# A change to a kernel

A Trainium2 kernel in Tile. Each change is traced through the code before it is run; then its result is given, and at the end why.

## The inputs

From the reference program:

~~~python
D_MODEL = 1024
BATCH = 1
SEQ = 256
DEPTH = 2
GRID_W = 64
CTX_LEN = 256
N_MOD = 9
D_FF = 2816
GLA_HEADS = 4
GLA_DK = 64
GLA_DV = 128
GLA_GATE_RANK = 16
GLA_TAU = 16.0
GLA_CHUNK = 64
FOURIER_GROUPS = 4
FOURIER_CH = 128
MLA_HEADS = 8
MLA_NOPE = 64
MLA_ROPE = 32
MLA_V = 64
MLA_Q_RANK = 384
MLA_KV_RANK = 256
ROPE_BASE = 10000.0
Q_BLOCK = 128
N_BRANCH = 3
BRANCH_W = 512
EPS = 1e-6
IN_SPLIT = (
    ('gla_q', GLA_HEADS * GLA_DK),
    ('gla_k', GLA_HEADS * GLA_DK),
    ('gla_v', GLA_HEADS * GLA_DV),
    ('gla_g', GLA_HEADS * GLA_DV),
    ('gla_a_f', GLA_GATE_RANK),
    ('gla_a_b', GLA_GATE_RANK),
    ('fourier', FOURIER_GROUPS * FOURIER_CH),
    ('mla_cq', MLA_Q_RANK),
    ('mla_ckv', MLA_KV_RANK),
    ('mla_kr', MLA_ROPE),
    ('gates', N_BRANCH * D_MODEL),
)
D_IN = sum(s for _, s in IN_SPLIT)
kernel_name = 'hybrid_gla_fnet_mla_macaron'
_drawn_inputs = setup_inputs
def setup_inputs(seed: int = 0) -> dict:
    key = jax.random.key(seed)
    ks = jax.random.split(key, 21)
    L, D = DEPTH, D_MODEL
    def nrm(k, shape, scale=1.0):
        return scale * jax.random.normal(k, shape, jnp.float32)
    return {
        'x': nrm(ks[0], (BATCH, SEQ, D)),
        'c': nrm(ks[1], (BATCH, D)),
        'ctx': nrm(ks[2], (BATCH, CTX_LEN, D)),
        'c_ctx': nrm(ks[3], (D,)),
        'w_mod': nrm(ks[4], (L, D, N_MOD * D), 0.5 * D ** -0.5),
        'b_mod': nrm(ks[5], (L, N_MOD * D), 0.01),
        'norm_pre': 1.0 + nrm(ks[6], (L, 3, D), 0.02),
        'norm_post': 1.0 + nrm(ks[7], (L, 3, D), 0.02),
        'ffn_w_gate': nrm(ks[8], (L, 2, D, D_FF), D ** -0.5),
        'ffn_w_up': nrm(ks[9], (L, 2, D, D_FF), D ** -0.5),
        'ffn_w_down': nrm(ks[10], (L, 2, D_FF, D), D_FF ** -0.5),
        'w_in': nrm(ks[11], (L, D, D_IN), D ** -0.5),
        'gla_w_decay': nrm(ks[12], (L, 2, GLA_GATE_RANK, GLA_HEADS * GLA_DK), GLA_GATE_RANK ** -0.5),
        'gla_b_decay': nrm(ks[13], (L, 2, GLA_HEADS * GLA_DK), 0.01),
        'gla_norm': 1.0 + nrm(ks[14], (L, GLA_DV), 0.02),
        'mla_q_norm': 1.0 + nrm(ks[15], (L, MLA_Q_RANK), 0.02),
        'mla_w_uq': nrm(ks[16], (L, MLA_Q_RANK, MLA_HEADS * (MLA_NOPE + MLA_ROPE)), MLA_Q_RANK ** -0.5),
        'mla_kv_norm': 1.0 + nrm(ks[17], (L, MLA_KV_RANK), 0.02),
        'mla_w_ukv': nrm(ks[18], (L, MLA_KV_RANK, MLA_HEADS * (MLA_NOPE + MLA_V)), MLA_KV_RANK ** -0.5),
        'w_branch': nrm(ks[19], (L, N_BRANCH, BRANCH_W, D), BRANCH_W ** -0.5),
        'w_out': nrm(ks[20], (L, D, D), D ** -0.5),
    }
def setup_inputs(seed=0):
    import zlib
    import numpy as np
    out = dict(_drawn_inputs(seed))
    spreads = {}
    factors = {'b_mod': 2.719,
     'norm_pre': 3.586,
     'norm_post': 5.411,
     'gla_b_decay': 8.0,
     'gla_norm': 8.0,
     'mla_q_norm': 8.0,
     'mla_kv_norm': 8.0}
    for name, (base, spread) in spreads.items():
        noise = np.random.default_rng([zlib.crc32(name.encode()), seed]).standard_normal(out[name].shape)
        drawn = base * np.exp(spread * noise) if base else spread * noise
        out[name] = jnp.asarray(drawn.astype(out[name].dtype))
    for name, factor in factors.items():
        out[name] = (out[name] * factor).astype(out[name].dtype)
    return out
~~~

## The kernel

This version passes the check below. Parts that the changes do not touch are left out, as marked.

~~~python
from contextlib import ExitStack
import numpy as np
import concourse.bass as bass
import concourse.tile as tile
from concourse import mybir
F32 = mybir.dt.float32
F32R = mybir.dt.float32r
U32 = mybir.dt.uint32
AF = mybir.ActivationFunctionType
ALU = mybir.AluOpType
AX = mybir.AxisListType
PSUM = bass.MemoryType.PSUM
L = 2
D = 1024
NT = 8
FM = 22
M0 = 3
EPS = 1e-6
TAU = 1.0 / 16.0
SM = 96.0 ** -0.5
UNIT = 1024
SUB = 512
RAW_BUFS = 4
FIRST_BUFS = 4
C_BUFS = 37
SUB_AHEAD = 8, 9
PER = 5
PER_ATT = 4
HOLD_D, HOLD_O = 6, 8
V_PRE, V_POST, V_BMOD, V_GLAN, V_QN, V_KVN, V_BDEC, NV = 0, 48, 96, 240, 242, 248, 252, 260
C_ID, C_ONE, C_R, C_MASK, C_MH, C_32, NC_ = 0, 128, 256, 384, 544, 548, 549
X_, K_, V_, G_, CKV_, CQ_, FO_, GA_ = 0, 1, 5, 9, 13, 15, 18, 22
ORDER = ((0, 1, 2), (1, 0, 3))
SEAM = {mybir.EngineType.PE, mybir.EngineType.DVE, mybir.EngineType.Activation, mybir.EngineType.Pool}
DFT = (0, 128, 256, 385, 512, 641)
N_DFT = DFT[-1]
class _Nil:
    def __getattr__(self, _):
        return self
    def __call__(self, *a, **k):
        return self
    def __getitem__(self, _):
        return self
    def __enter__(self):
        return self
    def __exit__(self, *a):
        return False
class Stream:
    def __init__(self, k, order=None):
        self.k, self.order, self.dry = k, order, order is None
        self.seen = []
        self.cur = None
        if self.dry:
            return
        self.subs = []
        self.unit_subs = []
        for u, (key, n, raw) in enumerate(order):
            ids = []
            if raw:
                ids.append(len(self.subs))
                self.subs.append((u, 0, n, True))
            else:
                h = n if n <= SUB else ((n // 128 + 1) // 2) * 128
                for o in range(0, n, h):
                    ids.append(len(self.subs))
                    self.subs.append((u, o, min(h, n - o), False))
            self.unit_subs.append(ids)
        self.dma = 0
        self.held = [], []
        self.raw_t = {}
        self.left = [len(s) for s in self.unit_subs]
        self.done_units = 0
        self.split = 0
        self.parts = {}
        self.u = -1
        self.s = -1
    def _done(self, u):
        self.left[u] -= 1
        if self.left[u] == 0:
            self.raw_t.pop(u)
    def load(self):
        k = self.k
        if self.dry:
            return
        key, n, _ = self.order[self.dma]
        first = key[0] == "wm0"
        t = k.c([n], f"raw{self.dma}") if first else k.raw_p.tile([128, n], F32, tag="raw", name=f"raw{self.dma}")
        self.held[first].append(self.dma)
        k.nc.sync.dma_start(t, k.src(key))
        self.raw_t[self.dma] = t
        self.dma += 1
    def pump(self):
        k, nc = self.k, self.k.nc
        moved = True
        while moved:
            moved = False
            while self.dma < len(self.order):
                first = self.order[self.dma][0][0] == "wm0"
                n = FIRST_BUFS if first else RAW_BUFS
                if len(self.held[first]) >= n and self.left[self.held[first][-n]]:
                    break
                self.load()
                moved = True
            while self.split < len(self.subs):
                u, o, n, raw = self.subs[self.split]
                if raw:
                    self.split += 1
                    moved = True
                    continue
                if self.split > self.s + k.ahead or u >= self.dma:
                    break
                t = k.c([2, n], f"w{self.split}", F32R)
                hi, lo = t[:, 0, :], t[:, 1, :]
                w = self.raw_t[u][:, o:o + n]
                nc.scalar.copy(hi, w)
                nc.vector.tensor_tensor(lo, w, hi.bitcast(F32), ALU.subtract)
                self.parts[self.split] = (hi, lo, n)
                self._done(u)
                self.split += 1
                moved = True
    def unit(self, key, n, raw=False):
        if self.dry:
            self.seen.append((key, n, raw))
            return _Nil()
        self.u += 1
        assert self.order[self.u] == (key, n, raw), (self.order[self.u], key, n)
        self.cur = None
        if raw:
            self.s += 1
            self.pump()
            return self.raw_t[self.u]
        self.pos = SUB
        self.cur = (None, None, 0)
    def raw_done(self):
        if not self.dry:
            self._done(self.u)
    def next(self, n=128):
        if self.dry:
            return _Nil(), _Nil()
        hi, lo, size = self.cur
        if hi is None or self.pos >= size:
            if self.cur[0] is not None:
                self.parts.pop(self.s)
            self.s += 1
            self.pump()
            hi, lo, size = self.cur = self.parts[self.s]
            self.pos = 0
        p = self.pos
        self.pos += n
        assert self.pos <= size
        return hi[:, p:p + n], lo[:, p:p + n]
class K:
    def __init__(self, nc, tc, io, order=None):
        self.nc, self.tc, self.io = nc, tc, io
        self.dry = order is None
        self.W = Stream(self, order)
    def src(self, key):
        name, idx, a, b = key
        ap = self.io[name][idx]
        return ap if a is None else ap[:, a:b]
    def pools(self, ctx):
        P = lambda **k: ctx.enter_context(self.tc.tile_pool(**k))
        self.const = P(name="const", bufs=1)
        self.raw_p = P(name="raw", bufs=RAW_BUFS)
        self.c_p = P(name="c", bufs=C_BUFS)
        self.f_p = P(name="f", bufs=3)
        self.s_p = P(name="s", bufs=7)
        self.t_p = P(name="t", bufs=3)
        self.v_p = P(name="v", bufs=6)
        self.dram_p = P(name="rows", bufs=2, space=bass.MemoryType.DRAM)
        self.mm_p = P(name="mm", bufs=3, space=PSUM)
        self.aux_p = P(name="aux", bufs=5, space=PSUM)
    def c(self, shape, name, dt=F32):
        return self.c_p.tile([128] + list(shape), dt, tag="c", name=name)
    def rows(self, n, name, dt=F32):
        ts = [self.c([min(2, n - j), 512], f"{name}{j}", dt) for j in range(0, n, 2)]
        return [ts[j // 2][:, j % 2, :] for j in range(n)]
    def split_rows(self, n, name):
        return [self.rows(n, name + w, F32R) for w in "hl"]
    def s(self, name, shape=(512,), dt=F32):
        return self.s_p.tile([128] + list(shape), dt, tag="s", name=name)
    def f(self, name, shape):
        return self.f_p.tile([128] + list(shape), F32, tag="f", name=name)
    def t(self, name, n=256):
        return self.t_p.tile([128, n], F32, tag="t", name=name)
    def v(self, name, n):
        return self.v_p.tile([128, n], F32, tag=f"v{n}", name=name)
    def mm(self, name):
        return self.mm_p.tile([128, 512], F32, tag="mm", name=name)
    def aux(self, name, shape=(512,)):
        return self.aux_p.tile([128] + list(shape), F32, tag="aux", name=name)
    def setup(self):
        nc, c = self.nc, self.const
        self.cond = c.tile([128, NT, 32], F32, name="cond")
        self.cst = c.tile([128, NC_], F32, name="cst")
        self.vec = c.tile([128, NV], F32, name="vec")
        self.wdec = c.tile([64, 2, 256], F32, name="wdec")
        self.x = c.tile([128, 4, D], F32, name="x")
        self.sink = c.tile([128, D], F32, name="sink")
        nc.scalar.dma_start(self.cond, self.io["cond"])
        for j in range(4):
            nc.sync.dma_start(self.x[:, j, :], self.io["x"][j])
        nc.scalar.dma_start(self.cst, self.io["cst"])
        nc.scalar.dma_start(self.vec, self.io["vec"])
        nc.scalar.activation(self.cond, self.cond, AF.Silu)
        self.ident = self.cst[:, C_ID:C_ID + 128]
        self.ones = self.cst[:, C_ONE:C_ONE + 128]
        self.modv = [[None] * 9 for _ in range(L)]
    def setup_late(self):
        nc = self.nc
        nc.scalar.dma_start(self.wdec, self.io["wdec"])
        self.gnh = self.const.tile([128, L], F32, name="gnh")
        nc.vector.tensor_scalar(self.gnh, self.vec[:, V_GLAN:V_GLAN + L], 0.5, None, ALU.mult)
        self.cond_rows()
    def cond_rows(self):
        nc = self.nc
        self.cbc = [self.c([1024], f"cbc{r}") for r in range(2)]
        for r in range(2):
            nc.scalar.dma_start(self.cbc[r], self.io["crow"][r:r + 1, :].broadcast_to([128, 1024]))
            nc.scalar.activation(self.cbc[r], self.cbc[r], AF.Silu)
        self.junk = self.c([1024], "junk")
    def mod_finish(self, l, i, m, ts=slice(0, NT)):
        nc = self.nc
        n = ts.stop - ts.start
        o = V_BMOD + (l * 9 + i) * NT
        mt = m[:, ts, :]
        vb = lambda o: self.vec[:, o + ts.start:o + ts.stop].unsqueeze(2).broadcast_to([128, n, 2])
        nc.vector.tensor_tensor(mt, mt, vb(o), ALU.add)
        which, part = divmod(i, 3)
        g = (l * 3 + which) * NT
        if part == 1:
            nc.vector.scalar_tensor_tensor(mt, mt, 1.0, vb(V_PRE + g), ALU.add, ALU.mult)
        elif part == 2:
            nc.vector.scalar_tensor_tensor(mt, mt, 1.0 if which == 1 else 0.5, vb(V_POST + g), ALU.mult, ALU.mult)
    def mod_tile(self, name):
        m = self.const.tile([128, 32], F32, name=name)
        self.nc.gpsimd.memset(m, 0.0)
        return m, m.rearrange("p (r t) -> p t r", r=2)[:, 0:NT, :]
    def mod_chunk(self, l, i):
        nc = self.nc
        whole, m = self.mod_tile(f"m{l}_{i}")
        rs = [1] if l == L - 1 and i > 4 else [0, 1]
        for t in range(NT):
            w = self.W.unit(("wmod", (l, i, t), None, None), 1024, raw=True)
            for r in rs:
                nc.vector.scalar_tensor_tensor(w if r else self.junk, w, 1.0, self.cbc[r], ALU.mult, ALU.mult,
                                               accum_out=m[:, t, r:r + 1])
            self.W.raw_done()
            if t < NT - 1:
                yield
        self.mod_finish(l, i, m)
        self.modv[l][i] = m
        if i % 3 == 2:
            rows = self.dram_p.tile([32, 128], F32, tag="rows", name=f"rows{l}_{i}")
            tr = self.t("rowt", 32)
            nc.vector.transpose(tr, whole)
            nc.sync.dma_start(rows.rearrange("c (b q) -> b c q", q=32), tr)
            self.rows_of[l, i] = rows
    def gate_rows(self, l, i, rs):
        rows = self.rows_of[l, i]
        out = {}
        for r in rs:
            out[r] = self.c([D], f"gr{r}")
            row = rows[16 * r:16 * r + NT, :].rearrange("t q -> (t q)").unsqueeze(0)
            self.nc.sync.dma_start(out[r], row.broadcast_to([128, D]))
        return out
    def first_mod(self, t, m2, ps):
        nc = self.nc
        ps = ps[:, 64 * t:64 * t + 64]
        for u in range(2):
            w = self.W.unit(("wm0", (t, u), None, None), 1024, raw=True)
            for k4 in range(4):
                kt = 4 * u + k4
                for g in range(4):
                    o = 256 * k4 + 64 * g
                    nc.tensor.matmul(ps[32 * g:32 * g + 32, :], lhsT=self.cond[:, kt, :], rhs=w[:, o:o + 64],
                                     start=kt == 0, stop=kt == NT - 1)
            self.W.raw_done()
        tr = self.t("modt", 64)
        nc.vector.transpose(tr, ps)
        tr = tr.rearrange("p (a r) -> p a r", r=32)
        for a in range(2):
            nc.vector.tensor_copy(m2[a][:, t, :], tr[:, a, 0:2])
            self.mod_finish(0, a, m2[a], slice(t, t + 1))
    def start(self):
        nc = self.nc
        self.new_h("h00")
        mps = self.aux("mod")
        m2 = [self.mod_tile(f"m0_{a}")[1] for a in range(2)]
        self.modv[0][0:2] = m2
        ss, v, r = self.v("xs", 4), self.v("xv", 4), self.v("xr", 4)
        for j in range(4):
            xj = self.x[:, j, :]
            if j % 2:
                nc.vector.scalar_tensor_tensor(self.c([D], "xsq"), xj, 1.0 / D, xj, ALU.mult, ALU.mult, accum_out=ss[:, j:j + 1])
            else:
                nc.scalar.activation(self.sink, xj, AF.Square, scale=D ** -0.5, accum_out=ss[:, j:j + 1])
        nc.vector.tensor_scalar(v, ss, EPS, None, ALU.add)
        nc.gpsimd.tensor_tensor(r, v, self.cst[:, C_MH:C_MH + 4], ALU.pow)
        self.first_mod(0, m2, mps)
        nt = [self.c([2, 512], f"nt{u}") for u in range(4)]
        for hf in range(2):
            ns = []
            for j in (2 * hf, 2 * hf + 1):
                ns.append(self.c([D], f"n{j}"))
                if j % 2:
                    nc.vector.tensor_scalar(ns[-1], self.x[:, j, :], r[:, j:j + 1], None, ALU.mult)
                else:
                    nc.scalar.activation(ns[-1], self.x[:, j, :], AF.Copy, scale=r[:, j:j + 1])
            for u, p in enumerate(self.turned(ns)):
                (nc.scalar.copy if u % 2 else nc.vector.tensor_copy)(nt[u][:, :, 256 * hf:256 * hf + 256], p)
        pg = [self.mm("pg") for _ in range(M0)]
        pu = [self.aux("pu") for _ in range(M0)]
        for t in range(NT):
            if t:
                self.first_mod(t, m2, mps)
            for hf in range(2):
                self.pre_tile(0, 0, hf, t, nt[t // 2][:, t % 2, 256 * hf:256 * hf + 256])
            self.W.unit(("wgu0", (t,), None, None), M0 * 256)
            for m in range(M0):
                for p in (pg[m], pu[m]):
                    hi, lo = self.W.next()
                    self.acc(p, hi, lo, self.hi[t], self.lo[t], t == 0, t == NT - 1)
            if t == 3:
                self.setup_late()
        return list(zip(pg, pu))
    def rstd(self, sqs, invd, name):
        return self.rstd_of(self.sums(sqs, name), invd, name)
    def sums(self, sqs, name, n=256):
        nc = self.nc
        cps = self.aux(name + "c")
        for c in range(n // 128):
            for i, sq in enumerate(sqs):
                nc.tensor.matmul(cps[:, c:c + 1], lhsT=sq[:, 128 * c:128 * c + 128], rhs=self.ones[:, 0:1],
                                 start=i == 0, stop=i == len(sqs) - 1)
        return cps[:, 0:n // 128]
    def rstd_of(self, sums, invd, name):
        nc = self.nc
        nb = sums.shape[1] if not self.dry else 0
        v = self.v(name + "v", nb)
        nc.vector.tensor_scalar(v, sums, invd, EPS, ALU.mult, ALU.add)
        r = self.v(name + "r", nb)
        nc.gpsimd.tensor_tensor(r, v, self.cst[:, C_MH:C_MH + nb], ALU.pow)
        bc = self.aux(name + "b")
        for c in range(nb):
            nc.tensor.matmul(bc[:, 128 * c:128 * c + 128], lhsT=r[:, c:c + 1].broadcast_to([128, 128]), rhs=self.ident,
                             start=True, stop=True)
        return bc[:, 0:128 * nb]
    def new_h(self, name):
        self.hi, self.lo = self.split_rows(NT, name)
    def turned(self, ns):
        out = [self.aux("pt", (2, 256)) for _ in range(4)]
        for j, n in enumerate(ns):
            self.turn_tile(out, j, n)
        return out
    def turn_tile(self, out, j, n):
        for t in range(NT):
            self.nc.tensor.transpose(out[t // 2][:, t % 2, 128 * j:128 * j + 128], n[:, 128 * t:128 * t + 128], self.ident)
    def pre_tile(self, l, which, hf, t, n):
        nc = self.nc
        sl = slice(256 * hf, 256 * hf + 256)
        A, B = self.modv[l][3 * which + 1][:, t, hf:hf + 1], self.modv[l][3 * which][:, t, hf:hf + 1]
        tmp = self.t("pnt")
        hi, lo = self.hi[t][:, sl], self.lo[t][:, sl]
        nc.scalar.activation(hi, n, AF.Identity, bias=B, scale=A)
        if t % 2 == 0:
            nc.vector.tensor_scalar(tmp, n, A, B, ALU.mult, ALU.add)
            nc.vector.tensor_tensor(lo, tmp, hi.bitcast(F32), ALU.subtract)
        else:
            nc.scalar.activation(tmp, n, AF.Identity, bias=B, scale=A)
            nc.gpsimd.tensor_tensor(lo, tmp, hi.bitcast(F32), ALU.subtract)
    def mean_eps(self, sa, sb):
        v = self.v("nv", 1)
        self.nc.vector.scalar_tensor_tensor(v, sa, EPS, sb, ALU.add, ALU.add)
        return v
    def root(self, v):
        r = self.v("nr", 1)
        self.nc.gpsimd.tensor_tensor(r, v, self.cst[:, C_MH:C_MH + 1], ALU.pow)
        return r
    def residual(self, j, r, out):
        nc = self.nc
        sx = self.v("sx", 2)
        for h in range(2):
            sl = slice(512 * h, 512 * h + 512)
            xj = self.x[:, j, sl]
            nc.vector.scalar_tensor_tensor(xj, self.y[j][:, sl], r, xj, ALU.mult, ALU.add)
            if out:
                nc.sync.dma_start(self.io["out"][j - 2][:, sl], xj)
            else:
                nc.scalar.activation(self.sink[:, sl], xj, AF.Square, scale=D ** -0.5, accum_out=sx[:, h:h + 1])
        return sx
    def normed_x(self, j, r):
        n = self.c([D], f"n{j}")
        self.nc.vector.tensor_scalar(n, self.x[:, j, :], r, None, ALU.mult)
        return n
    def acc(self, ps, hi, lo, rhi, rlo, first, last):
        nc = self.nc
        nc.tensor.matmul(ps, lhsT=hi, rhs=rhi, start=first, stop=False)
        nc.tensor.matmul(ps, lhsT=lo, rhs=rhi, start=False, stop=False)
        nc.tensor.matmul(ps, lhsT=hi, rhs=rlo, start=False, stop=last)
    def dense(self, key, rhi, rlo, t0, name):
        ps = self.mm(name)
        nk = len(rhi)
        self.W.unit(key, nk * 128)
        for kt in range(nk):
            hi, lo = self.W.next()
            self.acc(ps[:, t0:512], hi, lo, rhi[kt][:, t0:512], rlo[kt][:, t0:512], kt == 0, kt == nk - 1)
        return ps
    def dense_pair(self, keys, t0, names):
        if t0:
            self.late()
            return [self.dense(k, self.hi, self.lo, t0, n) for k, n in zip(keys, names)]
        out, blocks = [], []
        for key, n in zip(keys, names):
            self.W.unit(key, 1024)
            blocks.append([self.W.next() for _ in range(NT)])
            out.append((self.aux if len(out) > 2 else self.mm)(n))
        for hf in range(2):
            sl = slice(256 * hf, 256 * hf + 256)
            for kt in range(NT):
                for ps, bl in zip(out, blocks):
                    hi, lo = bl[kt]
                    self.acc(ps[:, sl], hi, lo, self.hi[kt][:, sl], self.lo[kt][:, sl], kt == 0, kt == NT - 1)
                if hf == 0 and kt == NT - 4:
                    self.late()
        return out
    def halves(self, t0):
        return range(t0 // 256, 2)
    def down(self, key, ahi, alo, t0, gate, name, nxt, hold):
        nc = self.nc
        n = len(ahi)
        tiles = range(t0 // 128, 4)
        y = self.y = {j: self.c([D], f"{name}y{j}") for j in tiles}
        ss = {j: self.v(f"ss{j}", 2) for j in tiles}
        g = None
        def mul(ps, kt, w, j):
            sl = slice(128 * j, 128 * j + 128)
            hi, lo = ahi[kt][:, sl], alo[kt][:, sl]
            nc.tensor.matmul(ps, lhsT=hi, rhs=w[0], start=kt == 0, stop=False)
            nc.tensor.matmul(ps, lhsT=hi, rhs=w[1], start=False, stop=False)
            nc.tensor.matmul(ps, lhsT=lo, rhs=w[0], start=False, stop=kt == n - 1)
        def evac(ps, j, h):
            sl = slice(512 * h, 512 * h + 512)
            nc.scalar.activation(self.sink[:, sl], ps, AF.Square, scale=D ** -0.5, accum_out=ss[j][:, h:h + 1])
            nc.vector.tensor_tensor(y[j][:, sl], ps, g[j // 2][:, sl], ALU.mult)
        for h in range(2):
            ps = {j: (self.mm if h and j < 3 else self.aux)(name) for j in tiles}
            held = []
            for kt in range(n):
                if kt % 2 == 0:
                    self.W.unit(key(h, kt // 2), 1024)
                w = self.W.next(512)
                if h and kt >= n - hold:
                    held.append((kt, w))
                else:
                    for j in tiles:
                        mul(ps[j], kt, w, j)
                if g is None and kt == 1:
                    g = self.gate_rows(*gate, self.halves(t0))
                if kt % 2:
                    yield
            if h == 0:
                for j in tiles:
                    evac(ps[j], j, h)
        if nxt:
            self.new_h(f"h{nxt[0]}{nxt[1]}")
        with self.tc.manual_schedule(engines=SEAM):
            self.seam(list(tiles), held, ps, mul, evac, ss, nxt)
    def seam(self, tiles, held, ps, mul, evac, ss, nxt):
        full, last = len(tiles) == 4, tiles[-1]
        ns, sx = {}, {}
        turned = [self.aux("pt", (2, 256)) for _ in range(4)] if full and nxt else None
        def half(hf, banks, ts=range(NT)):
            for t in ts:
                self.pre_tile(*nxt, hf, t, banks[t // 2][:, t % 2, :])
        def close(j):
            ns[j] = self.normed_x(j, self.root(self.mean_eps(sx[j][:, 0:1], sx[j][:, 1:2])))
        for j in tiles:
            for i, (kt, w) in enumerate(held):
                if turned and j == last and i == 2 * len(held) // 3:
                    self.turn_tile(turned, 1, ns[1])
                mul(ps[j], kt, w, j)
            if turned and j == last:
                half(0, turned, range(2))
            evac(ps[j], j, 1)
            if nxt and j > tiles[0]:
                close(j - 1)
            r = self.root(self.mean_eps(ss[j][:, 0:1], ss[j][:, 1:2]))
            if turned and j == last:
                half(0, turned, range(2, 4))
            sx[j] = self.residual(j, r, nxt is None)
            if turned and j == last - 1:
                self.turn_tile(turned, 0, ns[0])
        if nxt:
            if turned:
                half(0, turned, range(4, 6))
            close(last)
            if turned:
                half(0, turned, range(6, NT))
            self.late = lambda: half(1, self.turned([ns[2], ns[3]]))
    def ffn(self, l, i, t0, nxt):
        nc = self.nc
        ahi, alo = [], []
        pend = None
        def epi(m, pg, pu):
            sg = self.s("sg")
            nc.scalar.activation(sg[:, t0:512], pg[:, t0:512], AF.Silu)
            nc.vector.tensor_tensor(sg[:, t0:512], sg[:, t0:512], pu[:, t0:512], ALU.mult)
            if m % 2 == 0:
                self.at = self.split_rows(2, f"a{m}")
            h, lo = self.at[0][m % 2], self.at[1][m % 2]
            nc.scalar.copy(h[:, t0:512], sg[:, t0:512])
            nc.vector.tensor_tensor(lo[:, t0:512], sg[:, t0:512], h[:, t0:512].bitcast(F32), ALU.subtract)
            ahi.append(h)
            alo.append(lo)
        key = lambda m, w: ("wgu", (l, i, m, w), None, None)
        if (l, i) == (0, 0):
            ps = self.start()
            self.mods = [self.mod_chunk(a, b) for a in range(L) for b in range(9) if (a, b) > (0, 1)]
        else:
            if self.mods:
                self.cond_rows()
            ps = []
            for m in range(0, 2, 2):
                ms = range(2)
                p = self.dense_pair([key(m_, w) for m_ in ms for w in range(2)], t0, ["pg", "pu"] * len(ms))
                ps += [(p[j], p[j + 1]) for j in range(0, len(p), 2)]
        for m, p in enumerate(ps):
            epi(m, *p)
        for m in range(len(ps), FM):
            pg = self.dense(key(m, 0), self.hi, self.lo, t0, "pg")
            yield
            pu = self.dense(key(m, 1), self.hi, self.lo, t0, "pu")
            epi(m, pg, pu)
            yield
        yield from self.down(lambda h, u: ("wd", (l, i, h, u), None, None), ahi, alo, t0, (l, 6 * i + 2), "d", nxt, HOLD_D)
    def mixer(self, l, ctx_out, nxt):
        nc = self.nc
        t0 = 0 if ctx_out else 256
        self.two = ctx_out
        W = self.W
        tabq = self.c([2, 512], "tabq")
        nc.scalar.dma_start(tabq, self.io["tabq"])
        def zin(idx, tt, name):
            return self.dense(("win", (l, idx), None, None), self.hi, self.lo, tt, name)
# ... lines 546 to 548 left out
        zr = self.s("zr")
        nc.vector.tensor_tensor(zr[64:128, :], zx[64:128, :], tabq[64:128, 0, :], ALU.mult)
        ps = self.aux("rk")
        nc.tensor.matmul(ps, lhsT=self.cst[64:128, C_R:C_R + 128], rhs=zr[64:128, :], start=True, stop=True)
        rk = self.s("rks")
        nc.scalar.copy(rk, ps)
# ... lines 555 to 557 left out
        for j in range(2):
# ... lines 559 to 561 left out
            ps = zin(K_ + 1 + 2 * j, t0, "zq")
            nc.scalar.activation(kq[j][1][:, t0:512], ps[:, t0:512], AF.Copy, scale=0.125)
            yield
        vt = self.rows(4, "vt")
        pv = [self.aux(f"v{c}") for c in range(4)]
        for u in range(4):
            W.unit(("win", (l, V_ + u), None, None), 1024)
            for j in range(2):
                kt = 2 * u + j
                hi, lo = W.next(512)
                for c in range(4):
                    sl = slice(128 * c, 128 * c + 128)
                    nc.tensor.matmul(pv[c], lhsT=self.hi[kt][:, sl], rhs=hi, start=kt == 0, stop=False)
                    nc.tensor.matmul(pv[c], lhsT=self.hi[kt][:, sl], rhs=lo, start=False, stop=False)
                    nc.tensor.matmul(pv[c], lhsT=self.lo[kt][:, sl], rhs=hi, start=False, stop=kt == NT - 1)
            yield
        for c in range(4):
# ... lines 579 to 581 left out
        for pr in range(2):
            sg = self.c([2, 512], "sgl")
            for j in range(2):
                ps = zin(G_ + 2 * pr + j, t0, "zg")
                th = self.s("th")
                nc.scalar.activation(th[:, t0:512], ps[:, t0:512], AF.Tanh, scale=0.5)
                nc.vector.scalar_tensor_tensor(sg[:, j, t0:512], th[:, t0:512], 1.0, ps[:, t0:512], ALU.add, ALU.mult)
                yield
            glas.append(self.gla(l, t0, pr, dec[pr], kq[pr], vt, sg, ya))
        for g in glas:
            self.add_chain(g)
        def normed(idx, n, tt, nv, name):
            z = self.rows(n, name + "z")
            accq = None
            for j in range(n):
                ps = zin(idx + j, tt, name)
                nc.scalar.copy(z[j][:, tt:512], ps[:, tt:512])
                sq = self.s(name + "q")
                nc.scalar.activation(sq[:, tt:512], ps[:, tt:512], AF.Square)
                if accq is None:
                    accq = sq
                else:
                    nc.gpsimd.tensor_tensor(accq[:, tt:512], accq[:, tt:512], sq[:, tt:512], ALU.add)
                yield
            rows = self.rows(2 * n, name, F32R)
            out = [rows[:n], rows[n:]]
            for hf in self.halves(tt):
                sl = slice(256 * hf, 256 * hf + 256)
                bc = self.rstd([accq[:, sl]], 1.0 / (128 * n), name)
                for j in range(n):
                    tmp = self.t(name + "t")
                    nc.vector.scalar_tensor_tensor(tmp, z[j][:, sl], self.vec[:, nv + j:nv + j + 1], bc, ALU.mult, ALU.mult)
                    nc.scalar.copy(out[0][j][:, sl], tmp)
                    nc.vector.tensor_tensor(out[1][j][:, sl], tmp, out[0][j][:, sl].bitcast(F32), ALU.subtract)
            self.ret = out
        yield from normed(CKV_, 2, 0, V_KVN + 2 * l, "ckv")
# ... lines 618 to 628 left out
        def keys(p):
            W.unit(("wukn", (l,), 256 * p, 256 * p + 256), 256)
            ps = self.mm("kn")
            for kt in range(2):
                hi, lo = W.next()
                self.acc(ps, hi, lo, ckv[0][kt], ckv[1][kt], kt == 0, kt == 1)
            hi, lo = self.split_rows(2, f"kk{p}")
            for j in range(2):
                a, b = slice(64 * j, 64 * j + 64), slice(64 - 64 * j, 128 - 64 * j)
                nc.scalar.copy(hi[j][a, :], ps[a, :])
                nc.vector.tensor_tensor(lo[j][a, :], ps[a, :], hi[j][a, :].bitcast(F32), ALU.subtract)
                nc.scalar.copy(hi[j][b, :], rk[b, :])
                nc.gpsimd.tensor_tensor(lo[j][b, :], rk[b, :], hi[j][b, :].bitcast(F32), ALU.subtract)
            return hi, lo
        vm = self.rows(4, "vm")
        W.unit(("wukv", (l,), None, None), 1024)
        pv = [self.aux(f"vm{c}") for c in range(4)]
        for kt in range(2):
            hi, lo = W.next(512)
            for c in range(4):
                sl = slice(128 * c, 128 * c + 128)
                nc.tensor.matmul(pv[c], lhsT=ckv[0][kt][:, sl], rhs=hi, start=kt == 0, stop=False)
                nc.tensor.matmul(pv[c], lhsT=ckv[0][kt][:, sl], rhs=lo, start=False, stop=False)
                nc.tensor.matmul(pv[c], lhsT=ckv[1][kt][:, sl], rhs=hi, start=False, stop=kt == 1)
        for c in range(4):
            (nc.scalar.copy if c % 2 else nc.vector.tensor_copy)(vm[c], pv[c])
        yield
        yc = [[], []]
        def attention():
            pend = None
            for p in range(4):
                kk = keys(p)
                yield
                qhi, qlo = self.split_rows(2, "q")
                for hh in range(2):
                    ps = self.dense(("wuq", (l, 2 * p + hh), None, None), cq[0], cq[1], t0, "uq")
                    q, hi = self.s("qs")[:, t0:512], qhi[hh][:, t0:512]
                    nc.vector.tensor_tensor(q, ps[:, t0:512], tabq[:, hh, t0:512], ALU.mult)
                    nc.scalar.copy(hi, q)
                    nc.vector.tensor_tensor(qlo[hh][:, t0:512], q, hi.bitcast(F32), ALU.subtract)
                    yield
                for hf in self.halves(t0):
                    for qt in range(2):
                        prs = []
                        for hh in range(2):
                            prs.append(self.scores(hf, qt, (qhi[hh], qlo[hh]), (kk[0][hh], kk[1][hh])))
                            if hh and pend:
                                self.values(*pend, vm, yc)
                            yield
# ... lines 678 to 685 left out
        def gate(b, m):
            ps = zin(GA_ + 8 * b + m, t0, "ga")
            x = self.s("tg")[:, t0:512]
            nc.scalar.activation(x, ps[:, t0:512], AF.Tanh, scale=0.5)
            return x
        def branch(b, m, x):
            ps = self.mm("br")
            for kt in range(4):
                if kt == 0 and b != 1:
                    W.unit(("wbr", (l, m), 512 * b, 1024 if b == 0 else 1536), 1024 if b == 0 else 512)
                hi, lo = W.next()
                self.acc(ps[:, t0:512], hi, lo, ys[b][0][kt][:, t0:512], ys[b][1][kt][:, t0:512], kt == 0, kt == 3)
            nc.vector.scalar_tensor_tensor(x, x, 1.0, ps[:, t0:512], ALU.add, ALU.mult)
# ... lines 699 to 764 left out
    def gla(self, l, t0, pr, dec, kq, vt, sg, ya):
# ... lines 766 to 802 left out
        sl = slice(t0, 512)
        big = [self.aux(f"big{hh}")[:, 0:n].rearrange("p (c t) -> p c t", t=128) for hh in range(2)]
        A = self.c([2, nch, 128], "A")
        dm = self.s("dm", (2, nch, 32))
        for lv, B in enumerate((64, 32, 16, 8, 4, 2, 1, 0)):
# ... lines 808 to 830 left out
            if B >= 16:
                M = max(B, 32)
# ... lines 833 to 902 left out
    def fourier(self, t0, zf, yb):
# ... lines 904 to 907 left out
        for g2 in range(2):
# ... lines 909 to 911 left out
            for hf in self.halves(t0):
                sl = slice(256 * hf, 256 * hf + 256)
                x = zf[g2][:, :, sl]
                X = self.f("fX", (2, 2, 128))
# ... lines 916 to 924 left out
                P = self.f("fP", (2, 2, 128))
# ... lines 926 to 943 left out
                yield
    def scores(self, hf, qt, q, kk):
        nc = self.nc
        n = 256 + 256 * hf
# ... lines 948 to 958 left out
        return pr
    def values(self, p, hf, qt, prs, vm, yc):
        nc = self.nc
        nk = 2 + 2 * hf
# ... lines 963 to 988 left out
    def add_chain(self, g):
        self.chains.append(g)
    def drain(self, g):
        if g in self.chains:
            for _ in g:
                pass
            self.chains.remove(g)
    def run(self, main, mods=True):
        self.per = PER
        for _ in main:
# ... lines 999 to 1009 left out
    def program(self):
# ... lines 1011 to 1016 left out
        for n, (l, which) in enumerate(phases):
# ... lines 1018 to 1023 left out
            else:
                self.run(self.ffn(l, which // 2, t0, nxt))
def emit(nc, tc, io):
    k = K(_Nil(), _Nil(), _Nil())
    k.pools(_Nil())
    k.program()
    order = k.W.seen
    with ExitStack() as ctx:
        k = K(nc, tc, io, order)
        k.pools(ctx)
        k.program()
# ... lines 1035 to 1042 left out
    for j, B in enumerate((4, 2, 1)):
# ... lines 1044 to 1066 left out
def _blocks(w, cols):
    k = w.shape[0] // 128
    return np.ascontiguousarray(w[:, cols].reshape(k, 128, -1, 128).transpose(2, 1, 0, 3)).reshape(-1, 128, k * 128)
def _perm():
    j = np.arange(32)
    return j // 16 * 16 + (j % 16 + 8) % 16
# ... lines 1073 to 1138 left out
def kernel(**inputs):
    import concourse.bacc as _bacc
    from concourse.bass_utils import run_bass_kernel_spmd as _run
    arrays = layouts({k: np.asarray(v) for k, v in inputs.items()})
    nc = _bacc.Bacc("TRN2", target_bir_lowering=False, num_devices=1, dynamic_dma_scratch_size=1024)
    io = {k: nc.dram_tensor(k, v.shape, mybir.dt.from_np(v.dtype), kind="ExternalInput").ap() for k, v in arrays.items()}
    io["out"] = nc.dram_tensor("out", (2, 128, D), F32, kind="ExternalOutput").ap()
    with tile.TileContext(nc) as tc:
        emit(nc, tc, io)
    r = _run(nc, [arrays], core_ids=[0])
    y = r.results[0]["out"]
    return np.ascontiguousarray(y).reshape(1, 256, D)
~~~

## The check

Each version is built for the chip and then run in the instruction-level simulator with its race detector on. The run must end, and the outputs must be finite and agree with the reference within bounds. A version can fail by a data race, a semaphore race, a deadlock, NaN or inf, wrong values, a read of memory that it has not written, or a refusal by the build. The simulator fills memory that was never written with NaN and refuses most reads of bytes that still belong to an earlier tile. Tile gives a tile its slot at its first write; tiles of one tag take their slots in the order in which the code first writes them, while other ready work may be reordered; a deadlock over slots is found when the kernel is built.

## Change 1, to the kernel above

~~~diff
--- before.py
+++ after.py
@@ -50,6 +50,7 @@
         self.k, self.order, self.dry = k, order, order is None
         self.seen = []
         self.cur = None
+        self.lazy = False
         if self.dry:
             return
         self.subs = []
@@ -91,6 +92,8 @@
         self.dma += 1
     def pump(self):
         k, nc = self.k, self.k.nc
+        if self.dry:
+            return
         moved = True
         while moved:
             moved = False
@@ -142,7 +145,8 @@
             if self.cur[0] is not None:
                 self.parts.pop(self.s)
             self.s += 1
-            self.pump()
+            if not self.lazy or self.s not in self.parts:
+                self.pump()
             hi, lo, size = self.cur = self.parts[self.s]
             self.pos = 0
         p = self.pos
@@ -195,11 +199,12 @@
         self.cst = c.tile([128, NC_], F32, name="cst")
         self.vec = c.tile([128, NV], F32, name="vec")
         self.wdec = c.tile([64, 2, 256], F32, name="wdec")
-        self.x = c.tile([128, 4, D], F32, name="x")
-        self.sink = c.tile([128, D], F32, name="sink")
+        self.x = c.tile([128, 4, D + 1], F32, name="x")
+        self.sink = c.tile([128, D + 1], F32, name="sink")
+        nc.gpsimd.memset(self.x[:, :, D:D + 1], (D * EPS) ** 0.5)
         nc.scalar.dma_start(self.cond, self.io["cond"])
         for j in range(4):
-            nc.sync.dma_start(self.x[:, j, :], self.io["x"][j])
+            nc.sync.dma_start(self.x[:, j, 0:D], self.io["x"][j])
         nc.scalar.dma_start(self.cst, self.io["cst"])
         nc.scalar.dma_start(self.vec, self.io["vec"])
         nc.scalar.activation(self.cond, self.cond, AF.Silu)
@@ -290,11 +295,11 @@
         self.modv[0][0:2] = m2
         ss, v, r = self.v("xs", 4), self.v("xv", 4), self.v("xr", 4)
         for j in range(4):
-            xj = self.x[:, j, :]
+            xj = self.x[:, j, 0:D]
             if j % 2:
                 nc.vector.scalar_tensor_tensor(self.c([D], "xsq"), xj, 1.0 / D, xj, ALU.mult, ALU.mult, accum_out=ss[:, j:j + 1])
             else:
-                nc.scalar.activation(self.sink, xj, AF.Square, scale=D ** -0.5, accum_out=ss[:, j:j + 1])
+                nc.scalar.activation(self.sink[:, 0:D], xj, AF.Square, scale=D ** -0.5, accum_out=ss[:, j:j + 1])
         nc.vector.tensor_scalar(v, ss, EPS, None, ALU.add)
         nc.gpsimd.tensor_tensor(r, v, self.cst[:, C_MH:C_MH + 4], ALU.pow)
         self.first_mod(0, m2, mps)
@@ -304,10 +309,10 @@
             for j in (2 * hf, 2 * hf + 1):
                 ns.append(self.c([D], f"n{j}"))
                 if j % 2:
-                    nc.vector.tensor_scalar(ns[-1], self.x[:, j, :], r[:, j:j + 1], None, ALU.mult)
+                    nc.vector.tensor_scalar(ns[-1], self.x[:, j, 0:D], r[:, j:j + 1], None, ALU.mult)
                 else:
-                    nc.scalar.activation(ns[-1], self.x[:, j, :], AF.Copy, scale=r[:, j:j + 1])
-            for u, p in enumerate(self.turned(ns)):
+                    nc.scalar.activation(ns[-1], self.x[:, j, 0:D], AF.Copy, scale=r[:, j:j + 1])
+            for u, p in enumerate(self.turned(self.banks(), list(enumerate(ns)))):
                 (nc.scalar.copy if u % 2 else nc.vector.tensor_copy)(nt[u][:, :, 256 * hf:256 * hf + 256], p)
         pg = [self.mm("pg") for _ in range(M0)]
         pu = [self.aux("pu") for _ in range(M0)]
@@ -347,15 +352,28 @@
                              start=True, stop=True)
         return bc[:, 0:128 * nb]
     def new_h(self, name):
-        self.hi, self.lo = self.split_rows(NT, name)
-    def turned(self, ns):
-        out = [self.aux("pt", (2, 256)) for _ in range(4)]
-        for j, n in enumerate(ns):
-            self.turn_tile(out, j, n)
+        self.h2 = [[self.c([2, 512], f"{name}{j}{w}", F32R) for j in range(NT // 2)] for w in "hl"]
+        self.hi, self.lo = ([h[t // 2][:, t % 2, :] for t in range(NT)] for h in self.h2)
+    def banks(self):
+        return [self.aux("pt", (2, 256)) for _ in range(4)]
+    def turned(self, out, ns):
+        for t in range(NT):
+            for j, n in ns:
+                self.nc.tensor.transpose(out[t // 2][:, t % 2, 128 * j:128 * j + 128], n[:, 128 * t:128 * t + 128], self.ident)
         return out
-    def turn_tile(self, out, j, n):
-        for t in range(NT):
-            self.nc.tensor.transpose(out[t // 2][:, t % 2, 128 * j:128 * j + 128], n[:, 128 * t:128 * t + 128], self.ident)
+    def pre_pair(self, l, which, hf, u, bank):
+        nc = self.nc
+        sl = slice(256 * hf, 256 * hf + 256)
+        A, B = (self.modv[l][3 * which + a] for a in (1, 0))
+        tmp = self.s("pnt", (2, 256))
+        for w in range(2):
+            t = 2 * u + w
+            nc.scalar.activation(tmp[:, w, :], bank[:, w, :], AF.Identity, bias=B[:, t, hf:hf + 1], scale=A[:, t, hf:hf + 1])
+        def parts():
+            hi, lo = self.h2[0][u][:, :, sl], self.h2[1][u][:, :, sl]
+            nc.vector.tensor_copy(hi, tmp)
+            nc.vector.tensor_tensor(lo, tmp, hi.bitcast(F32), ALU.subtract)
+        return parts
     def pre_tile(self, l, which, hf, t, n):
         nc = self.nc
         sl = slice(256 * hf, 256 * hf + 256)
@@ -377,21 +395,16 @@
         r = self.v("nr", 1)
         self.nc.gpsimd.tensor_tensor(r, v, self.cst[:, C_MH:C_MH + 1], ALU.pow)
         return r
-    def residual(self, j, r, out):
-        nc = self.nc
-        sx = self.v("sx", 2)
-        for h in range(2):
-            sl = slice(512 * h, 512 * h + 512)
-            xj = self.x[:, j, sl]
-            nc.vector.scalar_tensor_tensor(xj, self.y[j][:, sl], r, xj, ALU.mult, ALU.add)
-            if out:
-                nc.sync.dma_start(self.io["out"][j - 2][:, sl], xj)
-            else:
-                nc.scalar.activation(self.sink[:, sl], xj, AF.Square, scale=D ** -0.5, accum_out=sx[:, h:h + 1])
-        return sx
+    def residual(self, j, r):
+        xj = self.x[:, j, 0:D]
+        self.nc.vector.scalar_tensor_tensor(xj, self.y[j], r, xj, ALU.mult, ALU.add)
+    def squares(self, j):
+        sx = self.v("sx", 1)
+        self.nc.scalar.activation(self.sink, self.x[:, j, :], AF.Square, scale=D ** -0.5, accum_out=sx)
+        return self.root(sx)
     def normed_x(self, j, r):
         n = self.c([D], f"n{j}")
-        self.nc.vector.tensor_scalar(n, self.x[:, j, :], r, None, ALU.mult)
+        self.nc.vector.tensor_scalar(n, self.x[:, j, 0:D], r, None, ALU.mult)
         return n
     def acc(self, ps, hi, lo, rhi, rlo, first, last):
         nc = self.nc
@@ -411,6 +424,7 @@
             self.late()
             return [self.dense(k, self.hi, self.lo, t0, n) for k, n in zip(keys, names)]
         out, blocks = [], []
+        self.W.lazy = True
         for key, n in zip(keys, names):
             self.W.unit(key, 1024)
             blocks.append([self.W.next() for _ in range(NT)])
@@ -421,8 +435,10 @@
                 for ps, bl in zip(out, blocks):
                     hi, lo = bl[kt]
                     self.acc(ps[:, sl], hi, lo, self.hi[kt][:, sl], self.lo[kt][:, sl], kt == 0, kt == NT - 1)
-                if hf == 0 and kt == NT - 4:
+                if hf == 0 and kt == NT - 3:
                     self.late()
+                    self.W.lazy = False
+                    self.W.pump()
         return out
     def halves(self, t0):
         return range(t0 // 256, 2)
@@ -467,37 +483,51 @@
         with self.tc.manual_schedule(engines=SEAM):
             self.seam(list(tiles), held, ps, mul, evac, ss, nxt)
     def seam(self, tiles, held, ps, mul, evac, ss, nxt):
-        full, last = len(tiles) == 4, tiles[-1]
-        ns, sx = {}, {}
-        turned = [self.aux("pt", (2, 256)) for _ in range(4)] if full and nxt else None
-        def half(hf, banks, ts=range(NT)):
-            for t in ts:
-                self.pre_tile(*nxt, hf, t, banks[t // 2][:, t % 2, :])
+        full, first, last = len(tiles) == 4, tiles[0], tiles[-1]
+        ns, rx = {}, {}
+        ahead = full and nxt
+        pts = self.banks() if ahead else None
+        parts = []
+        def pair():
+            u = len(parts)
+            parts.append(self.pre_pair(*nxt, 0, u, pts[u]))
         def close(j):
-            ns[j] = self.normed_x(j, self.root(self.mean_eps(sx[j][:, 0:1], sx[j][:, 1:2])))
+            ns[j] = self.normed_x(j, rx[j])
         for j in tiles:
             for i, (kt, w) in enumerate(held):
-                if turned and j == last and i == 2 * len(held) // 3:
-                    self.turn_tile(turned, 1, ns[1])
+                if ahead and j >= last - 1 and i == len(held) // 2:
+                    t = j - last + 1
+                    self.turned(pts, [(t, ns[t])])
                 mul(ps[j], kt, w, j)
-            if turned and j == last:
-                half(0, turned, range(2))
+            if ahead and j == last:
+                pair()
+                parts[0]()
+            if nxt and j > first:
+                rx[j - 1] = self.squares(j - 1)
+            if ahead and j == last:
+                pair()
             evac(ps[j], j, 1)
-            if nxt and j > tiles[0]:
+            r = self.root(self.mean_eps(ss[j][:, 0:1], ss[j][:, 1:2]))
+            if ahead and j == last:
+                parts[1]()
+                pair()
+            if nxt and j > first:
                 close(j - 1)
-            r = self.root(self.mean_eps(ss[j][:, 0:1], ss[j][:, 1:2]))
-            if turned and j == last:
-                half(0, turned, range(2, 4))
-            sx[j] = self.residual(j, r, nxt is None)
-            if turned and j == last - 1:
-                self.turn_tile(turned, 0, ns[0])
+            self.residual(j, r)
+            if not nxt:
+                self.nc.sync.dma_start(self.io["out"][j - 2], self.x[:, j, 0:D])
         if nxt:
-            if turned:
-                half(0, turned, range(4, 6))
+            if ahead:
+                parts[2]()
+                pair()
+            rx[last] = self.squares(last)
+            if ahead:
+                parts[3]()
             close(last)
-            if turned:
-                half(0, turned, range(6, NT))
-            self.late = lambda: half(1, self.turned([ns[2], ns[3]]))
+            def late():
+                for u, bank in enumerate(self.turned(self.banks(), [(0, ns[2]), (1, ns[3])])):
+                    self.pre_pair(*nxt, 1, u, bank)()
+            self.late = late
     def ffn(self, l, i, t0, nxt):
         nc = self.nc
         ahi, alo = [], []
~~~

### Trace

1. Hunks in order.
   - `Stream`: a flag `lazy`; `pump` returns early when dry; `next` pumps only if not lazy or the part is missing.
   - `setup`: `x` becomes [128,4,1025] and `sink` [128,1025]; a Pool memset fills column 1024 of each row; the loads go to `0:D`.
   - `start`: slices `0:D`; `turned` gets banks and (position, tile) pairs.
   - `new_h`: keeps the pair tiles as `h2` (tag c). `turned`/`banks` replace `turn_tile`. `pre_pair` is new: tmp in tag s, two ACT ops, then a DVE copy and subtract.
   - `residual` is one 1024-wide op. `squares` uses tag v1 and a 1025-wide ACT op.
   - `dense_pair`: lazy around the weights; `late` moves from kt 4 to kt 5, then a pump.
   - `seam`: new order of transposes, pairs, squares and closes; output by one DMA per j.

2. Dry pass. `k.program()` runs with `_Nil`. The new explicit `self.W.pump()` in `dense_pair` would touch `self.order` as None, but `if self.dry: return` closes that. `banks()` returns a real list of four Nils, so `out[t // 2]` and `enumerate` work. `self.hi, self.lo = (... for h in self.h2)` unpacks exactly two lists of 8.

3. The epsilon column. `memset(self.x[:, :, D:D+1], (D * EPS) ** 0.5)` writes 0.032. `squares` computes the sum of (x·D^-0.5)² over 1025 columns: mean(x²) + 1.024e-3/1024 = mean + 1e-6. The old form was `sx0 + EPS + sx1`, the same value. `root(sx)` then raises it to the power as before. Column 1024 is written only by that memset: every other printed write of `x` ends at D. So it is initialised before the first `squares`, with Tile's tracked dependency. Output `self.sink` is also 1025 wide, matching `self.x[:, j, :]`; in `start` it is `self.sink[:, 0:D]`. The row stride of 4100 bytes keeps fp32 alignment, which is all that the Trainium skill asks of an operand start.

4. Space. The growth is 16 bytes for `x` and 4 for `sink`, at most 64 with padding. The printed pools add to roughly 221 KB against 224 KiB less the 1 KiB scratch, but lines are left out, so the total cannot be formed; the growth is small.

5. `residual(j, r)`: `self.y[j]` is [128,1024], its halves written by `evac(.,j,0)` and `evac(.,j,1)`. The call follows both. For the last phase `io["out"][j - 2]` is [128,1024] and the source `0:D` matches; j is 2, 3.

6. `h2` layout. `rows(8, ...)` made four [2,512] tiles per part, hi first; `new_h` makes the same four and four. `h2[0][u][:, :, sl]` is [128,2,256], covering tiles t=2u and 2u+1. `tmp[:, w, :]` matches t=2u+w. A comes from modv 3·which+1, B from 3·which, as in `pre_tile`. Each is a [128,1] pointer into `m[:, t, hf:hf+1]`.

7. Does the DVE copy into F32R round as the ACT write did? Output dtype governs, and DVE already writes F32R in every `lo`; `lo` is tmp minus the stored `hi`, so hi+lo follows tmp. The Trainium skill does not say more on float32r rounding in a DVE copy; no printed line contradicts it. This is a residual risk for precision.

8. PSUM. With four tiles, h=1 uses mm for j 0..2 and aux for j=3. `pts` takes four aux: 1+4=5, equal to `bufs=5`. The h=0 aux tiles are evacuated by `evac(ps[j], j, h)` before the seam. Then `dense_pair` with four keys uses three mm and one aux, and `late` four more: five again, freed by the half-0 `pre_pair` reads and `evac(3)`. All of those precede in code. Each `pts` bank is [2,256] fp32 = 2048 bytes, one bank, and transposes into it do not accumulate; the matmul groups are in other banks.

9. Seam by hand, held=6.
   - j=0: muls, evac, root, residual(0).
   - j=1: muls, squares(0) → rx[0], evac, root, close(0) → ns[0], residual(1).
   - j=2: at i=3, t=0, transposes of ns[0] into columns 0:128; squares(1), evac, close(1) → ns[1], residual(2).
   - j=3: at i=3, t=1, transposes of ns[1] into 128:256. Then pair 0 reads the whole 256 columns, both halves written.
   - Rest of j=3: parts[0], squares(2), pair 1, evac, root, parts[1], pair 2, close(2), residual(3).
   - After the loop: parts[2], pair 3, squares(3), parts[3], close(3).

   `pair` uses u = 0..3 with `len(parts)`; each `parts[u]` follows its pair. Every read is of something earlier in code, so, slots apart, fixed engine orders over the same code order give no cycle. For tiles 2,3 only, `ahead` is false and `first` is 2; close(2) runs at j=3 and close(3) at the end.

10. Can tag v1 (6 slots) run out? The sequence is nv0, nr0, sx0, rx0, nv1, nr1, then sx1 takes nv0's slot, long read. At most about four are live (rx, r, nv, sx). `ss` stays in v2 with four of six.

11. Tag s, 7 slots. In the seam at most two `pnt` are live (pair 1 with its `parts[1]` pending, then pair 2 only after `parts[1]()`). In `late` each is consumed at once by `()`. No printed earlier s tile has a reader after a seam or inside `dense_pair`: `sg` is finished in `epi`, and `rk` is made after the mixer's beginning.

12. Tag c, 37 slots. The order changes after the last muls: h0, h1, ns2, h2, h3, ns3. By j=2 with 6 held kt there remain 6 `ahi/alo` tiles, 4 y, 2 gate rows, 6 weights, up to 9 ahead, 3 for `cbc` and `junk`, ns0 and ns1: 32. The last muls release 12, and 8 h tiles plus two ns then fit. ns0 is freed by the j=2 transposes, earlier than before.

13. Does `lazy` lose a weight part? Key width 1024 gives two subs of 512. Four keys advance `s` by 8. `self.s not in self.parts` calls `pump`, whose split limit is `s + ahead`, so the lookup is served as before. The pump after `late` needs new slots while 8 blocks are held for hf=1. Live then: 8 blocks, up to 9 new, 8 h, ns2/ns3, 3 cbc/junk: about 30 of 37. Moreover, where no lookup misses, the splits now follow `late` in code. The t0 branch never sets `lazy`.

14. `late` at kt 5 writes columns 256:512 of `h2`; remaining hf=0 matmuls read 0:256, and hf=1 matmuls come later in code, ordered by Tile.

15. Weighing: no fault was found in the printed lines. The riskiest new access is the 1025-wide read in `squares`, closed by the memset of `D:D+1`; next is slot pressure in the reordered seam, closed by the counts in steps 8 and 12. Unseen lines in `program` and the mixer leave a little doubt. The forecast is a pass.

Verdict before the run: it passes the check (chance of passing: 86 in 100).

### Result

The version passed the check. It also gave the right result on a Trainium2 chip.

## Why change 1 passed

A near version read memory that it had not written, or went out of bounds:

~~~text
RuntimeError: Attempt to read data for psum tensor pt_3175 (id: 62) accessed memory that's potentially conflicting with
  - d_2404 (line 195, 
~~~

From that version to this one:

~~~diff
--- before.py
+++ after.py
@@ -502,23 +502,24 @@
             if ahead and j == last:
                 pair()
+                parts[0]()
+            if nxt and j > first:
+                rx[j - 1] = self.squares(j - 1)
+            if ahead and j == last:
+                pair()
             evac(ps[j], j, 1)
             r = self.root(self.mean_eps(ss[j][:, 0:1], ss[j][:, 1:2]))
+            if ahead and j == last:
+                parts[1]()
+                pair()
             if nxt and j > first:
-                if ahead and j == last:
-                    parts[1]()
-                    pair()
                 close(j - 1)
             self.residual(j, r)
             if not nxt:
                 self.nc.sync.dma_start(self.io["out"][j - 2], self.x[:, j, 0:D])
-                continue
-            if ahead and j == last - 1:
-                pair()
-                parts[0]()
-            if ahead and j == last:
+        if nxt:
+            if ahead:
                 parts[2]()
                 pair()
-            rx[j] = self.squares(j)
-        if nxt:
+            rx[last] = self.squares(last)
             if ahead:
                 parts[3]()
~~~

The weak place is pair 0 in `seam`. `pre_pair` has ACT read `bank[:, w, :]`, all 256 columns. The j=2 transposes of `ns[0]` fill only columns 0:128 of `pts`, and columns 128:256 come from `ns[1]` during the muls of j=3, at `i == len(held) // 2`. Here the first `pair()` stands under `if ahead and j == last:` after those muls, so both halves precede it in code and Tile orders the read.

The near version also ran `pair()` and `parts[0]()` under `if ahead and j == last - 1:`, at the end of j=2. Half of that `pt` bank had then not been written and still held an earlier tile. The message names a read of `pt_3175` conflicting with `d_2404`. `d` is the name `ffn` gives the `down` accumulators, so the older tile is likely one of the `aux` banks of h=0; the message is cut before more detail. Moving the call after the second transpose is what removes it.

The deciding rule comes from the section on the check and from the message: most reads of bytes that still belong to an earlier tile are refused, this one among them. This version also gave the right result on a chip.

The trace in hindsight. Step 9 decided it: "both halves written" before pair 0, although step 15 ranks other accesses as riskiest. Two false details, neither affecting the result.

Step 2, "would touch `self.order` as None": `self.dma` is evaluated first and is set only after the dry return, so that lookup would fail first; the new guard still closes it.

Step 7, "DVE already writes F32R in every `lo`": `pre_tile` for odd t, and `keys` for the `rk` rows, write `lo` with `nc.gpsimd.tensor_tensor`.

The other counts recompute: 5 aux banks, 32 and 30 c tiles, 8 subs. Steps 4, 12 and 13 lean on left-out lines (among them the value of `k.ahead`). The result settles the rounding doubt of step 7 within the check's bounds, and the space and slot doubts.

To carry over. When a reordering moves a reader of a PSUM bank that several transposes fill in pieces, check that every piece the read spans is written earlier in code, per loop trip, not merely that the bank has been written.
